# A change to a kernel

A Trainium2 kernel in raw Bass. Each change is traced through the code before it is run; then its result is given, and at the end why.

## The inputs

From the reference program:

~~~python
D_MODEL = 1024
BATCH = 1
SEQ = 256
DEPTH = 1
DEC_BATCH = 1
DEC_SEQ = 1024
PAST_LEN = 128
GRID_W = 64
HEAD_DIM = 64
N_Q_HEADS = 8
N_KV_HEADS = 2
ATTN_WIDTH = N_Q_HEADS * HEAD_DIM
KV_WIDTH = N_KV_HEADS * HEAD_DIM
Q_BLOCK = 128
ROPE_THETA = 10000.0
GLA_HEADS = 4
GLA_DK = 64
GLA_DV = 128
GLA_KW = GLA_HEADS * GLA_DK
GLA_VW = GLA_HEADS * GLA_DV
GLA_LOWRANK = 16
GLA_GATE_NORM = 16.0
GLA_CHUNK = 64
N_EXPERTS = 16
EXPERT_FF = 1024
EC_CAPACITY = 2
PLE_DIM = 256
NORM_EPS = 1e-6
IN_WIDTH = (ATTN_WIDTH + 2 * KV_WIDTH + 2 * GLA_KW + 2 * GLA_VW
            + 2 * GLA_LOWRANK + 2 * D_MODEL)
kernel_name = "hybrid_gqa_gla_ec_encoder"
_drawn_inputs = setup_inputs
def setup_inputs(seed: int = 0) -> dict:
    key = jax.random.key(seed)
    ks = jax.random.split(key, 32)
    f32 = jnp.float32
    nrm = lambda k, s, sc: jax.random.normal(k, s, f32) * sc
    gain = lambda k, s: 1.0 + 0.02 * jax.random.normal(k, s, f32)
    D = D_MODEL
    return {
        "x_prompt": nrm(ks[0], (BATCH, SEQ, D), 1.0),
        "x_sample": nrm(ks[1], (DEC_BATCH, DEC_SEQ, D), 1.0),
        "p_prompt": nrm(ks[2], (DEPTH, BATCH, SEQ, PLE_DIM), 1.0),
        "p_sample": nrm(ks[3], (DEPTH, DEC_BATCH, DEC_SEQ, PLE_DIM), 1.0),
        "g_mix": gain(ks[4], (DEPTH, D)),
        "w_in": nrm(ks[5], (DEPTH, D, IN_WIDTH), D ** -0.5),
        "q_norm": gain(ks[6], (DEPTH, HEAD_DIM)),
        "k_norm": gain(ks[7], (DEPTH, HEAD_DIM)),
        "w_af": nrm(ks[8], (DEPTH, GLA_LOWRANK, GLA_KW), GLA_LOWRANK ** -0.5),
        "b_af": nrm(ks[9], (DEPTH, GLA_KW), 0.1),
        "w_ab": nrm(ks[10], (DEPTH, GLA_LOWRANK, GLA_KW), GLA_LOWRANK ** -0.5),
        "b_ab": nrm(ks[11], (DEPTH, GLA_KW), 0.1),
        "gla_norm": gain(ks[12], (DEPTH, GLA_DV)),
        "w_attn_up": nrm(ks[13], (DEPTH, ATTN_WIDTH, D), ATTN_WIDTH ** -0.5),
        "w_gla_up": nrm(ks[14], (DEPTH, GLA_VW, D), GLA_VW ** -0.5),
        "w_out": nrm(ks[15], (DEPTH, D, D), D ** -0.5),
        "g_moe": gain(ks[16], (DEPTH, D)),
        "w_router": nrm(ks[17], (DEPTH, D, N_EXPERTS), D ** -0.5),
        "w_gate_e": nrm(ks[18], (DEPTH, N_EXPERTS, D, EXPERT_FF), D ** -0.5),
        "w_up_e": nrm(ks[19], (DEPTH, N_EXPERTS, D, EXPERT_FF), D ** -0.5),
        "w_down_e": nrm(ks[20], (DEPTH, N_EXPERTS, EXPERT_FF, D), EXPERT_FF ** -0.5),
        "g_ple": gain(ks[21], (DEPTH, D)),
        "w_ple_gate": nrm(ks[22], (DEPTH, D, D), D ** -0.5),
        "w_ple_proj": nrm(ks[23], (DEPTH, PLE_DIM, D), PLE_DIM ** -0.5),
        "g_final": gain(ks[24], (D,)),
    }
def setup_inputs(seed=0):
    import zlib
    import numpy as np
    out = dict(_drawn_inputs(seed))
    spreads = {}
    factors = {'g_mix': 3.544,
     'q_norm': 8.0,
     'k_norm': 8.0,
     'b_af': 4.315,
     'b_ab': 4.243,
     'gla_norm': 6.504,
     'g_moe': 3.565,
     'g_ple': 8.0,
     'g_final': 2.852}
    for name, (base, spread) in spreads.items():
        noise = np.random.default_rng([zlib.crc32(name.encode()), seed]).standard_normal(out[name].shape)
        drawn = base * np.exp(spread * noise) if base else spread * noise
        out[name] = __import__('jax').numpy.asarray(drawn.astype(out[name].dtype))
    for name, factor in factors.items():
        out[name] = (out[name] * factor).astype(out[name].dtype)
    return out
~~~

## The kernel

This version passes the check below. Parts that the changes do not touch are left out, as marked.

~~~python
from contextlib import ExitStack
import concourse.bass as bass
from concourse import mybir
ALU = mybir.AluOpType
ACT = mybir.ActivationFunctionType
F32 = mybir.dt.float32
F32R = mybir.dt.float32r
U32 = mybir.dt.uint32
I32 = mybir.dt.int32
AX = mybir.AxisListType
ds = bass.ds
P = 128
D = 1024
KT = D // P
N_SAMPLE, N_PROMPT = 1024, 256
T = N_SAMPLE + N_PROMPT
# ... lines 17 to 19 left out
HEADS, KV_HEADS, HD = 8, 2, 64
QKV_W = (HEADS + 2 * KV_HEADS) * HD
GLA_H, DK, DV, LORA, CHUNK = 4, 64, 128, 16, 64
# ... lines 23 to 25 left out
WB = 256
# ... lines 27 to 29 left out
MID_BLOCKS = 5
# ... lines 31 to 34 left out
E = 16
FF = 1024
CAP_S, CAP_P = 2 * N_SAMPLE // E, 2 * N_PROMPT // E
CAP = CAP_S + CAP_P
PLE = 256
CW = 256
# ... lines 41 to 44 left out
        self.sem, self.steps, self.at, self.i = sem, steps, 0, 0
    def turn(self, i):
        assert self.at in (0, self.steps), (self.at, self.steps)
        self.at, self.i = 0, i
    def step(self, ins):
        ins.then_inc(self.sem, 1)
        self.at += 1
# ... lines 52 to 56 left out
        self.nc, self.ctx, self.io = nc, ctx, io
        self.in_use, self.old = [], []
        self.ps = ctx.enter_context(nc.psum_tensor("ps", [P, 8, 512], F32))
        self.ident = ctx.enter_context(nc.sbuf_tensor("ident", [P, P], F32))
# ... lines 61 to 66 left out
    def bank(self, n, width=512):
# ... lines 68 to 71 left out
    def sems(self, name, n):
        return [self.sem(f"{name}{b}") for b in range(n)]
    def kept_sems(self, name, n):
        return [self.nc.alloc_semaphore(name=f"{name}{b}") for b in range(n)]
# ... lines 76 to 96 left out
class HeldWeights:
    def __init__(self, source):
        self.source = source.rearrange("(k p) n -> p k n", p=P)
        self.kt = self.source.shape[1]
    def place(self, core, mem, tag):
        self.hi, self.lo = (mem.enter_context(core.nc.sbuf_tensor(f"{tag}_{half}", [P, self.kt, D], F32R)) for half in ("hi", "lo"))
class Splitter:
    def __init__(self, core, tag, pieces):
        self.pieces = pieces
        self.loaded = core.kept_sems(f"{tag}_loaded", len(pieces))
        self.high_done, self.done = core.kept_sems(f"{tag}_split", 2)
    def load(self, eng, n):
        w, k, c, raw = self.pieces[n]
        eng.dma_start(raw, w.source[:, k, c]).then_inc(self.loaded[n], 16)
    def wait_piece(self, eng, n):
        eng.wait_ge(self.done, n + 1)
    def high(self, act, n):
        w, k, c, raw = self.pieces[n]
        act.wait_ge(self.loaded[n], 16)
        act.activation(w.hi[:, k, c], raw, ACT.Copy).then_inc(self.high_done, 1)
    def low(self, eng, n):
        w, k, c, raw = self.pieces[n]
        eng.wait_ge(self.high_done, n + 1)
        eng.tensor_tensor(w.lo[:, k, c], raw, w.hi[:, k, c].bitcast(F32), ALU.subtract).then_inc(self.done, 1)
    def wait(self, eng):
        eng.wait_ge(self.done, len(self.pieces))
def nth(first, i=0, per=0):
# ... lines 124 to 127 left out
        sb = lambda name, dt: [mem.enter_context(core.nc.sbuf_tensor(f"{name}{b}", [P, KT, WB], dt)) for b in range(2)]
        self.raw = mem.enter_context(core.nc.sbuf_tensor("w_raw", [P, KT, WB], F32))
        self.hi, self.lo = sb("w_hi", F32R), sb("w_lo", F32R)
        self.blocks = core.io["w_blk"]
        self.loaded, self.high_done, self.low_done, self.used = (core.kept_sems("w_" + x, 2) for x in "loaded high low used".split())
    def load(self, eng, block):
        n, b, use = block
        eng.wait_ge(self.low_done[1 - b], use + b)
        n = n if isinstance(n, int) else ds(n, 1)
        src = self.blocks[n:n + 1] if isinstance(n, int) else self.blocks[n]
        eng.dma_start(self.raw[:, :, :], src.rearrange("o p k c -> (o p) k c")).then_inc(self.loaded[b], 16)
    def high(self, act, block):
        _, b, use = block
        act.wait_ge(self.loaded[b], use * 16 + 16)
        act.wait_ge(self.used[b], use)
        act.activation(self.hi[b][:, :, :], self.raw[:, :, :], ACT.Copy).then_inc(self.high_done[b], 1)
    def low(self, eng, block):
        _, b, use = block
        eng.wait_ge(self.high_done[b], use + 1)
        eng.tensor_tensor(self.lo[b][:, :, :], self.raw[:, :, :], self.hi[b][:, :, :].bitcast(F32),
                          ALU.subtract).then_inc(self.low_done[b], 1)
    def ready(self, pe, block):
        _, b, use = block
        pe.wait_ge(self.low_done[b], use + 1)
def stage_norm_and_token_major(core, ah, al, ring):
    nc, io = core.nc, core.io
    with ExitStack() as mem:
        sb = lambda name, shape, dt=F32: mem.enter_context(nc.sbuf_tensor(name, shape, dt))
# ... lines 156 to 160 left out
        SLOTS = 5
# ... lines 162 to 172 left out
        done = core.sems("tm_done", SLOTS)
        read = core.sems("tm_read", SLOTS)
# ... lines 175 to 228 left out
            def turn(t):
                act.wait_ge(tr_done, t + 1)
                act.activation(ah[:, :, tokens(t)], turned, ACT.Copy).then_inc(hi_done, 1)
            def product(m):
                (n, t), s, use = order[m], m % SLOTS, m // SLOTS
                if t < NT - 1:
                    act.wait_ge(done[s], signals(m) + 1)
                else:
                    act.wait_ge(ring.used[n % 2], n // 2 + 1)
                act.wait_ge(stored[s], use * 16)
                act.activation(out[:, s, :], core.bank(s, WB), ACT.Copy).then_inc(read[s], 1)
# ... lines 240 to 255 left out
            def turn(t):
                dve.wait_ge(hi_done, t + 1)
                dve.tensor_tensor(al[:, :, tokens(t)], turned, ah[:, :, tokens(t)].bitcast(F32), ALU.subtract).then_inc(lo_done, 1)
# ... lines 259 to 261 left out
            def product(m):
                (n, t), s, use = order[m], m % SLOTS, m // SLOTS
                pool.wait_ge(read[s], use + 1)
                pool.dma_start(core.tm[n, t], out[:, s, :]).then_inc(stored[s], 16)
# ... lines 266 to 270 left out
            def turn(t):
                if t == 0:
                    pe.wait_ge(s_const, 32)
                pe.wait_ge(xn_done[t % 2], t // 2 + 1)
                pe.wait_ge(lo_done, t)
                for k in range(KT):
                    last = pe.transpose(turned[:, k, :], xn[:, t % 2, k * P:(k + 1) * P], core.ident[:, :])
                last.then_inc(tr_done, 1)
# ... lines 279 to 290 left out
    nc, io = core.nc, core.io
# ... lines 292 to 295 left out
        sb = lambda name, shape, dt=F32: mem.enter_context(nc.sbuf_tensor(name, shape, dt))
# ... lines 297 to 319 left out
        PASSES = (MID_BLOCKS - 1) // 2
# ... lines 321 to 448 left out
def stage_attention(core, ah, al, ring, qt, kt, v):
    nc = core.nc
    ROUNDS = KV_HEADS
    with core.stage_memory() as mem:
        sb = lambda name, shape, dt=F32: mem.enter_context(nc.sbuf_tensor(name, shape, dt))
        fm_out = sb("a_fm_out", [P, 2, T])
        qs = sb("a_qs", [P, 2, T])
        ks = sb("a_ks", [P, T])
# ... lines 457 to 460 left out
        at = sb("a_at", [P, T])
# ... lines 462 to 465 left out
        JB, CH = GATE_BLOCKS // ROUNDS, len(CHUNKS_512)
        groups = [(j, t, c) for j in range(JB) for t in range(2) for c in range(CH)]
# ... lines 468 to 490 left out
        g_done = core.sem("a_g_done")
# ... lines 492 to 684 left out
def stage_gla(core, split_up):
    nc, io = core.nc, core.io
    HP, NCH = GLA_HP, T // CHUNK
    SEAM = N_SAMPLE // CHUNK
    FLAT = HP * T
    with core.stage_memory() as mem:
        sb = lambda name, shape, dt=F32: mem.enter_context(nc.sbuf_tensor(name, shape, dt))
# ... lines 692 to 722 left out
        ps = core.ps
        TWOS = PAIRS // 2
        TWO = [(a, h) for a in range(2) for h in range(GLA_H)]
        slot = lambda bank, a, h: ps[:, bank, (2 * a + h // 2) * P:(2 * a + h // 2 + 1) * P]
# ... lines 727 to 731 left out
        S = {n: core.sem("g_s_" + n) for n in names.split()}
# ... lines 733 to 928 left out
            def gather(l, twos):
                for n in twos:
                    use = l * TWOS + n
                    dve.wait_ge(S["lvl_mm"], use + 1)
                    for par in range(2):
                        dve.copy_predicated(att[:, 2 * n:2 * n + 2, par::2, :],
                                            mask[:, l, :].unsqueeze(1).unsqueeze(1).broadcast_to((P, 2, 2, P)),
                                            spread(2 * (use % 2) + par)).then_inc(S["lvl_read"], 1)
# ... lines 937 to 1000 left out
        def _(pool):
# ... lines 1002 to 1012 left out
            first = chunks(bb)[:, :, 0:1].broadcast_to((P, HP * NCH, CHUNK))
# ... lines 1014 to 1021 left out
def stage_merge(core, top, w_up, split_up, early):
    nc, io = core.nc, core.io
    with core.stage_memory() as mem:
        sb = lambda name, shape, dt=F32: mem.enter_context(nc.sbuf_tensor(name, shape, dt))
# ... lines 1026 to 1028 left out
        split_up.pieces = [piece[:3] + (places[(0, 1, 2, 1)[n]],) for n, piece in enumerate(split_up.pieces)]
# ... lines 1030 to 1035 left out
        place = lambda n: places[n].rearrange("p k c -> p (k c)")
# ... lines 1037 to 1048 left out
        S = one("const first_x_in xh xl mlo gate")
        S["x_in"] = core.kept_sems("m_s_x_in", 1)[0]
        S2 = two("up prod sum mhi out x1 sq ms rt xn tr xt rt_mm nmax ex aff aff_tr aff_out")
# ... lines 1052 to 1055 left out
        ps = core.ps
# ... lines 1057 to 1060 left out
        FT = KT
# ... lines 1062 to 1092 left out
        def _(pool):
# ... lines 1094 to 1099 left out
            def store(c):
                for b in range(2):
                    rows = ds(c * CW + b * P, P)
# ... lines 1103 to 1123 left out
        def walk(split, up, tail, out, late, loop):
# ... lines 1125 to 1143 left out
        def _(pe):
            def split(c):
                pass
            def up(c, fts=range(FT)):
                pe.wait_ge(S["xl"], c + 1)
                for ft in fts:
# ... lines 1150 to 1152 left out
                    cols = slice(ft * P, (ft + 1) * P)
# ... lines 1154 to 1159 left out
            def out(c):
                split_out.wait(pe)
                for b in range(2):
# ... lines 1163 to 1165 left out
                    for n in range(2):
                        for k in range(KT):
                            rows, cols = slice(b * P, (b + 1) * P), slice(n * 512, (n + 1) * 512)
# ... lines 1169 to 1191 left out
        def _(act):
            def gate(c, ft):
# ... lines 1194 to 1196 left out
            def split(c):
# ... lines 1198 to 1241 left out
        def _(dve):
            def split(c):
                if isinstance(c, int) and c == 0:
                    split_up.low(dve, 0)
                dve.wait_ge(S["xh"], c + 1)
                dve.tensor_tensor(xl[:, :, :], x[:, :, :], xh[:, :, :].bitcast(F32), ALU.subtract).then_inc(S["xl"], 1)
                if first_pass(c):
                    split_up.low(dve, 1)
                    split_up.low(dve, 2)
# ... lines 1251 to 1267 left out
            def low(c, ft):
                b, use = ft % 2, c * (FT // 2) + ft // 2
                dve.wait_ge(S2["mhi"][b], use + 1)
                dve.tensor_tensor(ml[:, ft, :], gates[:, ft % GS, 0, :], mh[:, ft, :].bitcast(F32), ALU.subtract).then_inc(S["mlo"], 1)
# ... lines 1272 to 1305 left out
class TopK:
    def __init__(self, core, mem, aff):
        sb = lambda name, shape, dt=F32: mem.enter_context(core.nc.sbuf_tensor(name, shape, dt))
        self.core, self.aff = core, aff
        self.val = sb("t_val", [E, CAP])
        self.pos = sb("t_pos", [E, CAP], U32)
        self.chain = Chain(core.kept_sems("t_chain", 1)[0], 0)
        self.rounds = [(slice(0, N_SAMPLE), n) for n in range(0, CAP_S, 8)] + [(slice(N_SAMPLE, T), n) for n in range(CAP_S, CAP, 8)]
        self.at = 0
        self.tr_done, self.done = core.kept_sems("t_done", 2)
    def place_results(self, core, mem):
        sb = lambda name, shape, dt=F32: mem.enter_context(core.nc.sbuf_tensor(name, shape, dt))
        self.posf = sb("t_posf", [E, CAP])
        self.idx = (sb("idx_s", [CAP_S, E], U32), sb("idx_p", [CAP_P, E], U32))
        self.gate = (sb("gate_s", [CAP_S, E]), sb("gate_p", [CAP_P, E]))
# ... lines 1321 to 1327 left out
    def rest(self, dve):
        link = lambda ins: self.chain.link(dve, ins)
        val, pos, posf, ps = self.val, self.pos, self.posf, self.core.ps
# ... lines 1331 to 1337 left out
        dve.tensor_copy(self.gate[1][:, :], ps[0:CAP_P, 3, 0:E]).then_inc(self.done, 1)
        dve.wait_ge(self.done, 1)
    def tensor(self, pe):
        pe.wait_ge(self.chain.sem, 3 * (CAP // 8) + 2)
        i16, ps = self.core.ident[0:E, 0:E], self.core.ps
        pe.transpose(ps[:, 0, 0:E], self.posf[:, 0:CAP_S], i16)
# ... lines 1344 to 1399 stand in the diff
                pool.wait_ge(S["x_tr"], e * XG)
                for g, size, _ in groups:
                    pool.tensor_copy(at_get[g][:, :], idx[g][:, ds(e, 1)]).then_inc(S["get_ready"], 1)
                pool.wait_ge(S["get_ready"], e * 2 + 2)
                for g, size, _ in groups:
                    pool.nop(nofuse=True)
                    pool.indirect_dma_start(rows[g][:, :], None, core.xm, bass.IndirectOffsetOnAxis(ap=at_get[g][:, 0:1], axis=0)
                                            ).then_inc(S["rows_in"], 16)
            def add(e):
                pool.wait_ge(S["added"], e * 32)
# ... lines 1410 to 1558 stand in the diff
        x = sb("l_x", [P, 2, D])
        xn = sb("l_xn", [P, 2, D])
        g1, g2 = sb("l_gain", [P, D]), sb("l_gain_final", [P, D])
        p = sb("l_p", [P, 2, PLE])
        AT = KT + PT
        th, tl = sb("l_th", [P, 2, AT, P], F32R), sb("l_tl", [P, 2, AT, P], F32R)
# ... lines 1565 to 1570 stand in the diff
        c2 = [Chain(core.sem(f"l_chain_b{b}"), 1 + NEWTON) for b in range(2)]
        ps = core.ps
        tbanks = [range(0, 4), range(4, 8), range(8, AT)]
        H = NT // 2
        block = mem.enter_context(nc.Block())
        def walk(norm, turn, gate, proj, close, loop):
# ... lines 1577 to 1596 left out
        def _(sp):
            def load(i, b):
                rows = ds(i * 2 * P + b * P, P)
                sp.wait_ge(S2["res"][b], i)
                sp.wait_ge(S2["tr"][b], i)
                sp.dma_start(x[:, b, :], core.x_res[rows, :]).then_inc(S2["x_in"][b], 16)
                sp.dma_start(p[:, b, :], io["p"][rows, :]).then_inc(S2["x_in"][b], 16)
            def store(i, b):
# ... lines 1605 to 1610 stand in the diff
            with sp.Fori(0, H - 1) as i:
                for b in range(2):
                    load(i + 1, b)
# ... lines 1614 to 1619 left out
        def _(pe):
            def turn(i, b):
                pe.wait_ge(S2["xn"][b], i + 1)
                pe.wait_ge(S2["lo"][1 - b], i + b)
                for n, ks in enumerate(tbanks):
                    for k in ks:
                        src = xn[:, b, k * P:(k + 1) * P] if k < KT else p[:, b, (k - KT) * P:(k - KT + 1) * P]
                        last = pe.transpose(ps[:, n, (k - ks[0]) * P:(k - ks[0] + 1) * P], src, core.ident[:, :])
                last.then_inc(S2["tr"][b], 1)
            def product(b, first, w, bank):
                for half in range(2):
                    cols = slice(half * 512, (half + 1) * 512)
                    for k in range(w.kt):
                        last = split3(pe, ps[:, bank + half, :], (th[:, b, first + k, :], tl[:, b, first + k, :]),
                                      (w.hi[:, k, cols], w.lo[:, k, cols]), k == 0, k == w.kt - 1)
                return last
            def gate(i, b):
                pe.wait_ge(S2["lo"][b], i + 1)
# ... lines 1638 to 1643 stand in the diff
        @block.scalar
        def _(act):
            def norm(i, b):
                act.wait_ge(S2["x_in"][b], i * 32 + 32)
                act.activation(sig[:, b, :], x[:, b, :], ACT.Square, accum_out=st[:, b, 0:1]).then_inc(S2["sq"][b], 1)
                act.wait_ge(S2["ms"][b], i + 1)
                act.activation(st[:, b, 2:3], st[:, b, 1:2], ACT.Sqrt).then_inc(S2["rt"][b], 1)
            def turn(i, b):
                act.wait_ge(S2["tr"][b], i + 1)
                act.wait_ge(S2["proj"][b], i)
                for n, ks in enumerate(tbanks):
# ... lines 1655 to 1660 stand in the diff
                act.activation(sig[:, b, :].rearrange("p (a n) -> p a n", a=2), ps[:, 3:5, :], ACT.Sigmoid).then_inc(S2["sig"][b], 1)
            def close(i, b):
                act.wait_ge(S2["res"][b], i + 1)
                act.activation(sig[:, b, :], y[:, b, :], ACT.Square, accum_out=st[:, b, 4:5]).then_inc(S2["sq2"][b], 1)
# ... lines 1665 to 1668 left out
        def _(dve):
            dve.wait_ge(S["const"], 32)
            def rstd(i, b, chain, at, ms, rt, sq):
                s = lambda n: st[:, b, at + n:at + n + 1]
                dve.wait_ge(S2[sq][b], i + 1)
                dve.tensor_scalar(s(1), s(0), 1.0 / D, EPS, ALU.mult, ALU.add).then_inc(S2[ms][b], 1)
# ... lines 1675 to 1683 left out
            def turn(i, b):
                dve.wait_ge(S2["hi"][b], i + 1)
                for n, ks in enumerate(tbanks):
                    t = slice(ks[0], ks[0] + len(ks))
# ... lines 1688 to 1693 stand in the diff
                dve.wait_ge(S2["proj"][b], i + 1)
                dve.wait_ge(S2["out"][b], i * 16)
                dve.tensor_tensor(halves(y), halves(sig), ps[:, 5:7, :], ALU.mult).then_inc(S2["mul"][b], 1)
                dve.wait_ge(S2["mul"][b], i + 1)
                dve.tensor_tensor(y[:, b, :], y[:, b, :], x[:, b, :], ALU.add).then_inc(S2["res"][b], 1)
# ... lines 1699 to 1701 left out
def program(nc, io, stages=None):
    with ExitStack() as ctx:
        core = Core(nc, ctx, io)
# ... lines 1705 to 1715 left out
        with ExitStack() as tail_mem:
            aff_hidden = tail_mem.enter_context(nc.sbuf_tensor("aff_hidden", [P, T], F32))
            top = TopK(core, tail_mem, aff_hidden[0:E, :])
            with ExitStack() as early_mem:
                early = early_mem.enter_context(nc.sbuf_tensor("early", [P, KT, WB], F32))
                w_up = HeldWeights(io["w_up"])
                split_up = Splitter(core, "m_up", [(w_up, slice(0, KT), slice(c * WB, (c + 1) * WB), early[:, :, :])
                                                   for c in range(D // WB)])
                stage_gla(core, split_up)
# ... lines 1725 to 1734 stand in the diff
    out = {"ident": np.eye(P, dtype=np.float32)}
    out["x"] = np.concatenate([w["x_sample"][0], w["x_prompt"][0]])
    out["g_mix"] = w["g_mix"][0]
    for name in ("q_norm", "k_norm", "w_router", "w_gate_e", "w_up_e", "w_down_e", "w_out", "w_ple_gate", "w_ple_proj",
# ... lines 1739 to 1766 left out
    cols = np.concatenate([qkv, lv, lq_lk, lr, lora, pad, gates], axis=1)
    out["w_blk"] = np.ascontiguousarray(cols.reshape(KT, P, W_BLOCKS, WB).transpose(2, 1, 0, 3))
    return out
def kernel(**inputs):
# ... lines 1771 to 1775 left out
    io = {n[3:]: nc.dram_tensor(n, a.shape, mybir.dt.from_np(a.dtype), kind="ExternalInput").ap() for n, a in arrays.items()}
    io["out"] = nc.dram_tensor("out", (T, D), F32, kind="ExternalOutput").ap()
# ... lines 1778 to 1780 left out
~~~

## The check

Each version is built for the chip and then run in the instruction-level simulator with its race detector on. The run must end, and the outputs must be finite and agree with the reference within bounds. A version can fail by a data race, a semaphore race, a deadlock, NaN or inf, wrong values, a read of memory that it has not written, or a refusal by the build. The simulator fills memory that was never written with NaN and refuses most reads of bytes that still belong to an earlier tile. The race detector takes semaphore waits and drains, with what follows from them, as order. Queue order serves between TensorE's matmuls and transposes, except in the row-tile case below; on another engine it does not order a compute instruction's write after an earlier compute instruction's read, whatever the distance. It also counts as data races, when nothing orders them, two engines on one PSUM bank and 32-partition quadrant, reads included; two matmuls from different row tiles of one tiling mode into one bank and quadrant; and two Pool instructions in which different Q7 cores both read or both write the same 16 partitions, the cores being counted from each operand's start partition. A wait on an engine's compute instruction covers its earlier compute instructions. Most reads of SBUF or PSUM bytes last written under another tensor's name are refused, padding included.

## Change 1, to the kernel above

~~~diff
--- before.py
+++ after.py
@@ -1344,56 +1344,77 @@
         pe.transpose(ps[0:CAP_P, 1, 0:E], self.posf[:, CAP_S:CAP], i16)
         pe.transpose(ps[:, 2, 0:E], self.val[:, 0:CAP_S], i16)
         pe.transpose(ps[0:CAP_P, 3, 0:E], self.val[:, CAP_S:CAP], i16).then_inc(self.tr_done, 1)
-def stage_experts(core, top, spare, ahead, w_mem):
+def stage_experts(core, top, spare, w_ahead, w_mem):
     nc, io = core.nc, core.io
     FB = FF // WB
     FT, DT = FF // P, D // P
+    HL, HALF_N = 2 * CAP, 256
     groups = ((0, CAP_S, 0), (1, CAP_P, CAP_S))
-    for tag, w in zip(("w_ple_gate", "w_ple_proj"), ahead):
-        w.place(core, w_mem, tag)
+    w_ahead.place(core, w_mem, "w_ple_gate")
     with core.stage_memory() as mem:
         sb = lambda name, shape, dt=F32: mem.enter_context(nc.sbuf_tensor(name, shape, dt))
         top.place_results(core, mem)
         idx, gate = top.idx, top.gate
-        w_gu = [sb(f"e_w_gu{n}", [P, 2, KT, WB]) for n in range(FB)]
-        w_d = [sb(f"e_w_d{n}", [P, KT, WB]) for n in range(FB)]
+        RING, BLOCKS = 4, 3 * FB
+        PASSES = BLOCKS // RING
+        raw = [sb(f"e_raw{n}", [P, KT, WB]) for n in range(RING)]
+        w_hi = [sb(f"e_w_hi{n}", [P, KT, WB], F32R) for n in range(RING)]
+        w_lo = [sb(f"e_w_lo{n}", [P, KT, WB], F32R) for n in range(RING)]
         rows = [sb("e_rows_s", [CAP_S, D]), sb("e_rows_p", [CAP_P, D])]
-        x = sb("e_x", [P, KT, CAP])
-        h = spare[:, :].rearrange("p (k c) -> p k c", c=CAP)
-        sig = sb("e_sig", [P, 2, CAP])
+        x = sb("e_x", [P, KT, HL], F32R)
+        h = sb("e_h", [P, KT, HL], F32R)
         yt = sb("e_yt", [P, 2, CAP])
         y = [sb("e_y_s", [CAP_S, D]), sb("e_y_p", [CAP_P, D])]
         at_get = [sb("e_at_get_s", [CAP_S, 1], U32), sb("e_at_get_p", [CAP_P, 1], U32)]
         at_put = [sb("e_at_put_s", [CAP_S, 1], U32), sb("e_at_put_p", [CAP_P, 1], U32)]
-        gu_in, gu_used = core.sems("e_gu_in", FB), core.sems("e_gu_used", FB)
-        d_in, d_used = core.sems("e_d_in", FB), core.sems("e_d_used", FB)
-        names = "get_ready rows_in x_tr x_read put_ready added y_tr y_read"
+        g_sum, sig, u_sum, hidden = (spare[:, n * 2 * CAP:(n + 1) * 2 * CAP].rearrange("p (b c) -> p b c", b=2) for n in range(4))
+        loaded, high_done, low_done, used = (core.sems("e_w_" + n, RING) for n in "loaded high low used".split())
+        names = "get_ready x_tr x_hi x_lo put_ready y_tr y_read g_done u_done dn_done"
         S = {n: core.sem("e_s_" + n) for n in names.split()}
-        S2 = {n: core.sems("e_s_" + n, 2) for n in "gu sig silu hid dn dn_read".split()}
-        w_gate, w_proj = ahead
-        splitter = Splitter(core, "e_ahead", [(w_gate, slice(0, KT), slice(n * WB, (n + 1) * WB), w_d[n][:, :, :]) for n in range(FB)]
-                            + [(w_proj, slice(k, k + 1), slice(0, D), (rows, y)[k][0][:, :].rearrange("p (o c) -> p o c", o=1))
-                               for k in range(2)])
+        S["rows_in"], S["added"] = core.kept_sems("e_s_dma", 2)
+        S2 = {n: core.sems("e_s_" + n, 2) for n in "g_copy u_copy dn_copy g_sum u_sum sig silu hid h_hi h_lo dn_read".split()}
+        splitter = Splitter(core, "e_ahead", [(w_ahead, slice(0, KT), slice(n * WB, (n + 1) * WB), raw[n][:, :, :]) for n in range(RING)])
         ps = core.ps
+        X_BANK, Y_BANK, QUARTER = 6, 7, D // 4
         x_groups = ((0, range(0, 3)), (2, range(3, 6)), (4, range(6, 8)))
         XG = len(x_groups)
-        x_bank = lambda n: n % 2
-        UP_AT = 256
+        x_group_after = {at: n for n, (at, _) in enumerate(x_groups)}
+        PAIRS_W = BLOCKS // 2
+        block_use = lambda e, j: (j % RING, e * PASSES + j // RING)
         block = mem.enter_context(nc.Block())
+        def walk(split, turn, hidden_pair, down_pair, loop):
+            def expert(e, more):
+                for q in range(PAIRS_W):
+                    nxt = (e, q + 1) if q + 1 < PAIRS_W else (e + 1, 0)
+                    step = (lambda n: split(nxt[0], 2 * nxt[1] + n)) if q + 1 < PAIRS_W or more else (lambda n: None)
+                    if q < FB:
+                        hidden_pair(e, q, step)
+                    else:
+                        down_pair(e, q - FB, step, more)
+            split(0, 0)
+            split(0, 1)
+            for n in range(XG):
+                turn(0, n)
+            with loop(0, E - 1) as e:
+                expert(e, True)
+            expert(E - 1, False)
         @block.sync
         def _(sp):
-            cols = lambda w, e, n: w[ds(e, 1), :, n * WB:(n + 1) * WB].rearrange("o (k p) c -> (o p) k c", p=P)
-            for n in range(len(splitter.pieces)):
+            for n in range(RING):
                 splitter.load(sp, n)
+            splitter.wait(sp)
             with sp.Fori(0, E) as e:
-                for n in range(FB):
-                    sp.wait_ge(gu_used[n], e)
-                    for m, w in enumerate(("w_gate_e", "w_up_e")):
-                        sp.dma_start(w_gu[n][:, m, :, :], cols(io[w], e, n)).then_inc(gu_in[n], 16)
-                splitter.wait(sp)
-                for n in range(FB):
-                    sp.wait_ge(d_used[n], e)
-                    sp.dma_start(w_d[n][:, :, :], cols(io["w_down_e"], e, n)).then_inc(d_in[n], 16)
+                for j in range(BLOCKS):
+                    slot, use = block_use(e, j)
+                    w, n = (("w_gate_e", "w_up_e")[j % 2], j // 2) if j < 2 * FB else ("w_down_e", j - 2 * FB)
+                    sp.wait_ge(low_done[slot], use)
+                    sp.dma_start(raw[slot][:, :, :], io[w][ds(e, 1), :, n * WB:(n + 1) * WB].rearrange("o (k p) c -> (o p) k c", p=P)
+                                 ).then_inc(loaded[slot], 16)
+        def split_low(eng, e, j):
+            slot, use = block_use(e, j)
+            eng.wait_ge(high_done[slot], use + 1)
+            eng.tensor_tensor(w_lo[slot][:, :, :], raw[slot][:, :, :], w_hi[slot][:, :, :].bitcast(F32),
+                              ALU.subtract).then_inc(low_done[slot], 1)
         @block.gpsimd
         def _(pool):
             def gather(e):
@@ -1410,149 +1431,213 @@
                 for g, size, _ in groups:
                     pool.tensor_copy(at_put[g][:, :], idx[g][:, ds(e, 1)]).then_inc(S["put_ready"], 1)
                 pool.wait_ge(S["put_ready"], e * 2 + 2)
-                pool.wait_ge(S["y_read"], e * 4 + 4)
+                pool.wait_ge(S["y_read"], e * 8 + 8)
                 for g, size, _ in groups:
                     pool.nop(nofuse=True)
                     pool.indirect_dma_start(core.x_res, bass.IndirectOffsetOnAxis(ap=at_put[g][:, 0:1], axis=0), y[g][:, :], None,
                                             compute_op=ALU.add).then_inc(S["added"], 16)
             core.clear_old(pool)
-            for n in range(len(splitter.pieces)):
+            for n in range(RING):
                 splitter.low(pool, n)
-            splitter.wait(pool)
+            def lows(e, first, last):
+                for j in range(first, last, 2):
+                    split_low(pool, e, j)
+            split_low(pool, 0, 1)
             pool.wait_ge(top.done, 1)
             gather(0)
-            with pool.Fori(0, E - 1) as e:
+            lows(0, 3, 6)
+            gather(1)
+            lows(0, 7, BLOCKS)
+            with pool.Fori(1, E - 1) as e:
+                lows(e, 1, 4)
+                add(e - 1)
+                lows(e, 5, 6)
                 gather(e + 1)
-                add(e)
+                lows(e, 7, BLOCKS)
+            lows(E - 1, 1, 4)
+            add(E - 2)
+            lows(E - 1, 5, BLOCKS)
             add(E - 1)
             pool.wait_ge(S["added"], 32 * E)
         @block.tensor
         def _(pe):
             top.tensor(pe)
+            def product(bank, slot, cols, src, before=lambda k: None):
+                for k in range(KT):
+                    before(k)
+                    high = (ps[:, bank, 0:HL], w_hi[slot][:, k, cols], src[:, k, :])
+                    low = (ps[:, bank, 0:HALF_N], w_lo[slot][:, k, cols], src[:, k, 0:HALF_N])
+                    for out, w, r in (high, low) if k == 0 else (low, high):
+                        last = pe.matmul(out, w, r, start=(k == 0 and w is high[1]), stop=(k == KT - 1 and w is high[1]))
+                return last
             def turn(e, n):
                 pe.wait_ge(S["rows_in"], e * 32 + 32)
-                pe.wait_ge(S["x_read"], e * XG + max(n - 1, 0) if n < 2 else e * XG + 1)
-                for k in x_groups[n][1]:
+                pe.wait_ge(S["x_lo"], e * XG + n)
+                ks = x_groups[n][1]
+                for k in ks:
                     for g, size, first in groups:
-                        o = (k - x_groups[n][1][0]) * CAP + first
-                        last = pe.transpose(ps[:, x_bank(n), o:o + size], rows[g][:, k * P:(k + 1) * P], core.ident[0:size, 0:size])
+                        o = (k - ks[0]) * CAP + first
+                        last = pe.transpose(ps[:, X_BANK, o:o + size], rows[g][:, k * P:(k + 1) * P], core.ident[0:size, 0:size])
                 last.then_inc(S["x_tr"], 1)
-            def gate_up(e):
-                pe.wait_ge(S["x_read"], e * XG + XG)
-                for ft in range(FT):
-                    b, n = ft % 2, ft // 2
-                    if b == 0:
-                        pe.wait_ge(gu_in[n], e * 32 + 32)
-                    pe.wait_ge(S2["hid"][b], e * (FT // 2) + ft // 2)
-                    cols = slice((ft % 2) * P, (ft % 2 + 1) * P)
-                    for m, at in ((0, 0), (1, UP_AT)):
-                        for k in range(KT):
-                            last = pe.matmul(ps[:, 3 + b, at:at + CAP], w_gu[n][:, m, k, cols], x[:, k, :], start=(k == 0),
-                                             stop=(k == KT - 1))
-                    last.then_inc(S2["gu"][b], 1) if b == 0 else last.then_inc(gu_used[n], 1)
+            def hidden_pair(e, q, step):
+                if q == 0:
+                    pe.wait_ge(S["x_lo"], e * XG + XG)
+                for half in range(2):
+                    ft = 2 * q + half
+                    for m, (done, read) in enumerate((("g_done", "g_sum"), ("u_done", "u_sum"))):
+                        slot, use = block_use(e, 2 * q + m)
+                        if half == 0:
+                            pe.wait_ge(low_done[slot], use + 1)
+                        pe.wait_ge(S2[read][half], e * (FT // 2) + q)
+                        last = product(2 * m + half, slot, slice(half * P, (half + 1) * P), x)
+                        last.then_inc(used[slot] if half else S[done], 1)
             def turn_back(e, dt):
-                b = dt % 2
-                pe.wait_ge(S2["dn_read"][b], e * (DT // 2) + dt // 2 + 1)
-                half, o = dt // 4, (dt % 4) * P
-                if dt % 4 == 0:
-                    pe.wait_ge(S["y_read"], e * 4 + half * 2)
-                pe.transpose(ps[:, 2, o:o + P], yt[:, b, 0:CAP_S], core.ident[:, :])
-                last = pe.transpose(ps[0:CAP_P, 5, o:o + P], yt[:, b, CAP_S:CAP], core.ident[:, :])
-                if dt % 4 == 3:
+                pe.wait_ge(S2["dn_read"][dt % 2], e * (DT // 2) + dt // 2 + 1)
+                if dt % 2 == 0:
+                    pe.wait_ge(S["y_read"], e * 8 + dt)
+                o = (dt % 2) * P
+                pe.transpose(ps[:, Y_BANK, o:o + P], yt[:, dt % 2, 0:CAP_S], core.ident[:, :])
+                last = pe.transpose(ps[0:CAP_P, Y_BANK, QUARTER + o:QUARTER + o + P], yt[:, dt % 2, CAP_S:CAP], core.ident[:, :])
+                if dt % 2:
                     last.then_inc(S["y_tr"], 1)
-            def down(e, then):
-                for dt in range(DT):
-                    b, n = dt % 2, dt // 2
-                    if b == 0:
-                        pe.wait_ge(d_in[n], e * 16 + 16)
-                    pe.wait_ge(S2["dn_read"][b], e * (DT // 2) + dt // 2)
-                    for k in range(KT):
-                        if dt == 0 and k >= KT - 2:
-                            pe.wait_ge(S2["hid"][k % 2], e * (FT // 2) + FT // 2)
-                        last = pe.matmul(ps[:, 6 + b, 0:CAP], w_d[n][:, k, b * P:(b + 1) * P], h[:, k, :], start=(k == 0),
-                                         stop=(k == KT - 1))
-                    last.then_inc(S2["dn"][b], 1) if b == 0 else last.then_inc(d_used[n], 1)
-                    then(dt)
+            def down_pair(e, q, step, more):
+                for dt in range(4 * q, 4 * q + 4):
+                    half = dt % 2
+                    slot, use = block_use(e, 2 * FB + dt // 2)
+                    if half == 0:
+                        pe.wait_ge(low_done[slot], use + 1)
+                    pe.wait_ge(S2["dn_read"][half], e * (DT // 2) + dt // 2)
+                    def before(k):
+                        if dt == 0:
+                            if k == 0:
+                                for b in range(2):
+                                    pe.wait_ge(S2["h_lo"][b], e * (FT // 2) + FT // 2 - 1)
+                            if k >= KT - 2:
+                                pe.wait_ge(S2["h_lo"][k % 2], e * (FT // 2) + FT // 2)
+                    last = product(4 + half, slot, slice(half * P, (half + 1) * P), h, before)
+                    last.then_inc(used[slot] if half else S["dn_done"], 1)
+                    if more and dt in x_group_after:
+                        turn(e + 1, x_group_after[dt])
                     if dt:
                         turn_back(e, dt - 1)
-                turn_back(e, DT - 1)
-            def turn_next(e):
-                def after(dt):
-                    for n, (at, _) in enumerate(x_groups):
-                        if dt == at:
-                            turn(e + 1, n)
-                return after
+                if q == 1:
+                    turn_back(e, DT - 1)
             pe.wait_ge(top.done, 1)
-            for n in range(XG):
-                turn(0, n)
-            with pe.Fori(0, E - 1) as e:
-                gate_up(e)
-                down(e, turn_next(e))
-            gate_up(E - 1)
-            down(E - 1, lambda dt: None)
-        def gu_done(eng, e, ft):
-            if ft % 2 == 0:
-                eng.wait_ge(S2["gu"][0], e * (FT // 2) + ft // 2 + 1)
+            walk(lambda e, j: None, turn, hidden_pair, down_pair, pe.Fori)
+        def part_done(eng, e, j, half, even):
+            slot, use = block_use(e, j)
+            if half:
+                eng.wait_ge(used[slot], use + 1)
             else:
-                eng.wait_ge(gu_used[ft // 2], e + 1)
+                eng.wait_ge(S[even], e * FB + (j // 2 if j < 2 * FB else j - 2 * FB) + 1)
         @block.scalar
         def _(act):
-            for n in range(len(splitter.pieces)):
+            for n in range(RING):
                 splitter.high(act, n)
+            def split(e, j):
+                slot, use = block_use(e, j)
+                act.wait_ge(loaded[slot], use * 16 + 16)
+                act.wait_ge(used[slot], use)
+                act.activation(w_hi[slot][:, :, :], raw[slot][:, :, :], ACT.Copy).then_inc(high_done[slot], 1)
             def read_turned(e, n):
                 ks = x_groups[n][1]
                 act.wait_ge(S["x_tr"], e * XG + n + 1)
-                act.activation(x[:, ks[0]:ks[0] + len(ks), :], ps[:, x_bank(n), 0:len(ks) * CAP].rearrange("p (k c) -> p k c", c=CAP),
-                               ACT.Copy).then_inc(S["x_read"], 1)
-            def hidden(e):
-                for ft in range(FT):
-                    b = ft % 2
-                    gu_done(act, e, ft)
-                    act.wait_ge(S2["hid"][b], e * (FT // 2) + ft // 2)
-                    act.activation(sig[:, b, :], ps[:, 3 + b, 0:CAP], ACT.Sigmoid).then_inc(S2["sig"][b], 1)
-            def down(e, then):
-                for dt in range(DT):
-                    b = dt % 2
-                    if b == 0:
-                        act.wait_ge(S2["dn"][0], e * (DT // 2) + dt // 2 + 1)
-                    else:
-                        act.wait_ge(d_used[dt // 2], e + 1)
-                    act.activation(yt[:, b, :], ps[:, 6 + b, 0:CAP], ACT.Copy).then_inc(S2["dn_read"][b], 1)
-                    then(dt)
-            def read_next(e):
-                def after(dt):
-                    for n, (at, _) in enumerate(x_groups):
-                        if dt == at:
-                            read_turned(e + 1, n)
-                return after
-            for n in range(XG):
-                read_turned(0, n)
-            with act.Fori(0, E - 1) as e:
-                hidden(e)
-                down(e, read_next(e))
-            hidden(E - 1)
-            down(E - 1, lambda dt: None)
+                act.activation(x[:, ks[0]:ks[0] + len(ks), 0:CAP], ps[:, X_BANK, 0:len(ks) * CAP].rearrange("p (k c) -> p k c", c=CAP),
+                               ACT.Copy).then_inc(S["x_hi"], 1)
+            def copy_half(out, bank):
+                return act.activation(out, ps[:, bank, CAP:HL], ACT.Copy)
+            def high_of(e, ft):
+                act.wait_ge(S2["hid"][ft % 2], e * (FT // 2) + ft // 2 + 1)
+                if ft == 0:
+                    act.wait_ge(used[FB - 1], e * PASSES)
+                act.activation(h[:, ft, 0:CAP], hidden[:, ft % 2, :], ACT.Copy).then_inc(S2["h_hi"][ft % 2], 1)
+            def hidden_pair(e, q, step):
+                for half in range(2):
+                    ft = 2 * q + half
+                    use = e * (FT // 2) + q
+                    part_done(act, e, 2 * q, half, "g_done")
+                    act.wait_ge(S2["hid"][half], use)
+                    copy_half(g_sum[:, half, :], half).then_inc(S2["g_copy"][half], 1)
+                    if ft:
+                        high_of(e, ft - 1)
+                    act.wait_ge(S2["g_sum"][half], use + 1)
+                    act.activation(sig[:, half, :], g_sum[:, half, :], ACT.Sigmoid).then_inc(S2["sig"][half], 1)
+                    step(half)
+                    part_done(act, e, 2 * q + 1, half, "u_done")
+                    copy_half(u_sum[:, half, :], 2 + half).then_inc(S2["u_copy"][half], 1)
+                if q == FB - 1:
+                    high_of(e, FT - 1)
+            def down_pair(e, q, step, more):
+                for dt in range(4 * q, 4 * q + 4):
+                    part_done(act, e, 2 * FB + dt // 2, dt % 2, "dn_done")
+                    copy_half(yt[:, dt % 2, :], 4 + dt % 2).then_inc(S2["dn_copy"][dt % 2], 1)
+                    if dt % 4 < 2:
+                        step(dt % 4)
+                    if more and dt in x_group_after:
+                        read_turned(e + 1, x_group_after[dt])
+            walk(split, read_turned, hidden_pair, down_pair, act.Fori)
         @block.vector
         def _(dve):
             top.rest(dve)
             splitter.wait(dve)
-            with dve.Fori(0, E) as e:
-                for ft in range(FT):
-                    b = ft % 2
-                    dve.wait_ge(S2["sig"][b], e * (FT // 2) + ft // 2 + 1)
-                    dve.tensor_tensor(sig[:, b, :], ps[:, 3 + b, 0:CAP], sig[:, b, :], ALU.mult).then_inc(S2["silu"][b], 1)
-                    dve.wait_ge(S2["silu"][b], e * (FT // 2) + ft // 2 + 1)
-                    if ft == 0:
-                        dve.wait_ge(d_used[FB - 1], e)
-                    dve.tensor_tensor(h[:, ft, :], ps[:, 3 + b, UP_AT:UP_AT + CAP], sig[:, b, :], ALU.mult).then_inc(S2["hid"][b], 1)
-                dve.wait_ge(S["added"], e * 32)
-                for half in range(2):
-                    dve.wait_ge(S["y_tr"], e * 2 + half + 1)
-                    for g, size, _ in groups:
-                        dve.tensor_scalar(y[g][:, half * 512:(half + 1) * 512], ps[0:size, (2, 5)[g], :], gate[g][:, ds(e, 1)], None,
-                                          ALU.mult).then_inc(S["y_read"], 1)
-def stage_ple(core, w_gate, w_proj):
+            def split(e, j):
+                if j % 2 == 0:
+                    split_low(dve, e, j)
+            def read_turned(e, n):
+                ks = x_groups[n][1]
+                dve.wait_ge(S["x_hi"], e * XG + n + 1)
+                to = slice(ks[0], ks[0] + len(ks))
+                dve.tensor_tensor(x[:, to, CAP:HL], ps[:, X_BANK, 0:len(ks) * CAP].rearrange("p (k c) -> p k c", c=CAP),
+                                  x[:, to, 0:CAP].bitcast(F32), ALU.subtract).then_inc(S["x_lo"], 1)
+            def low_of(e, ft):
+                dve.wait_ge(S2["h_hi"][ft % 2], e * (FT // 2) + ft // 2 + 1)
+                dve.tensor_tensor(h[:, ft, CAP:HL], hidden[:, ft % 2, :], h[:, ft, 0:CAP].bitcast(F32), ALU.subtract
+                                  ).then_inc(S2["h_lo"][ft % 2], 1)
+            def add_halves(out, bank):
+                return dve.tensor_tensor(out, ps[:, bank, 0:CAP], out, ALU.add)
+            def hidden_pair(e, q, step):
+                for b in range(2):
+                    ft, use = 2 * q + b, e * (FT // 2) + q
+                    dve.wait_ge(S2["g_copy"][b], use + 1)
+                    add_halves(g_sum[:, b, :], b).then_inc(S2["g_sum"][b], 1)
+                    if ft:
+                        low_of(e, ft - 1)
+                    dve.wait_ge(S2["sig"][b], use + 1)
+                    dve.tensor_tensor(sig[:, b, :], g_sum[:, b, :], sig[:, b, :], ALU.mult).then_inc(S2["silu"][b], 1)
+                    dve.wait_ge(S2["u_copy"][b], use + 1)
+                    add_halves(u_sum[:, b, :], 2 + b).then_inc(S2["u_sum"][b], 1)
+                    dve.wait_ge(S2["silu"][b], use + 1)
+                    dve.wait_ge(S2["u_sum"][b], use + 1)
+                    dve.wait_ge(S2["h_lo"][b], use)
+                    dve.tensor_tensor(hidden[:, b, :], u_sum[:, b, :], sig[:, b, :], ALU.mult).then_inc(S2["hid"][b], 1)
+                    step(b)
+                if q == FB - 1:
+                    low_of(e, FT - 1)
+            def scale_back(e, quarter):
+                dve.wait_ge(S["y_tr"], e * 4 + quarter + 1)
+                for g, size, _ in groups:
+                    dve.tensor_scalar(y[g][:, quarter * QUARTER:(quarter + 1) * QUARTER],
+                                      ps[0:size, Y_BANK, g * QUARTER:(g + 1) * QUARTER], gate[g][:, ds(e, 1) if not isinstance(e, int) else slice(e, e + 1)],
+                                      None, ALU.mult).then_inc(S["y_read"], 1)
+            def down_pair(e, q, step, more):
+                if q == 0:
+                    dve.wait_ge(S["added"], e * 32)
+                for dt in range(4 * q, 4 * q + 4):
+                    b = dt % 2
+                    dve.wait_ge(S2["dn_copy"][b], e * (DT // 2) + dt // 2 + 1)
+                    add_halves(yt[:, b, :], 4 + b).then_inc(S2["dn_read"][b], 1)
+                    if dt % 4 < 2:
+                        step(dt % 4)
+                    if more and dt in x_group_after:
+                        read_turned(e + 1, x_group_after[dt])
+                    if dt >= 3 and dt % 2:
+                        scale_back(e, (dt - 3) // 2)
+                if q == 1:
+                    scale_back(e, 3)
+            walk(split, read_turned, hidden_pair, down_pair, dve.Fori)
+def stage_ple(core, w_gate):
     nc, io = core.nc, core.io
+    w_proj = HeldWeights(io["w_ple_proj"])
     PT = PLE // P
     with ExitStack() as mem:
         sb = lambda name, shape, dt=F32: mem.enter_context(nc.sbuf_tensor(name, shape, dt))
@@ -1565,6 +1650,8 @@
         sig = sb("l_sig", [P, 2, D])
         y = sb("l_y", [P, 2, D])
         st = sb("l_stat", [P, 2, 8])
+        w_proj.place(core, mem, "w_ple_proj")
+        split_proj = Splitter(core, "l_proj", [(w_proj, slice(0, PT), slice(0, D), y[:, :, :])])
         S = {"const": core.sem("l_s_const")}
         S2 = {n: core.sems("l_s_" + n, 2) for n in "x_in sq ms rt xn tr hi lo gate proj sig mul res sq2 ms2 rt2 y out".split()}
         c1 = [Chain(core.sem(f"l_chain_a{b}"), 1 + NEWTON) for b in range(2)]
@@ -1605,6 +1692,7 @@
                 sp.wait_ge(S2["y"][b], i + 1)
                 sp.dma_start(io["out"][ds(i * 2 * P + b * P, P), :], y[:, b, :]).then_inc(S2["out"][b], 16)
             load(0, 0)
+            split_proj.load(sp, 0)
             sp.dma_start(g1[:, :], io["g_ple"].partition_broadcast(P)).then_inc(S["const"], 16)
             load(0, 1)
             sp.dma_start(g2[:, :], io["g_final"].partition_broadcast(P)).then_inc(S["const"], 16)
@@ -1638,6 +1726,7 @@
                 pe.wait_ge(S2["sig"][1 - b], i + b)
                 product(b, 0, w_gate, 3).then_inc(S2["gate"][b], 1)
             def proj(i, b):
+                split_proj.wait(pe)
                 pe.wait_ge(S2["mul"][1 - b], i + b)
                 product(b, KT, w_proj, 5).then_inc(S2["proj"][b], 1)
             walk(skip, turn, gate, proj, skip, pe.Fori)
@@ -1655,6 +1744,8 @@
                     ins = act.activation(th[:, b, ks[0]:ks[0] + len(ks), :],
                                          ps[:, n, 0:len(ks) * P].rearrange("p (k c) -> p k c", c=P), ACT.Copy)
                 ins.then_inc(S2["hi"][b], 1)
+                if isinstance(i, int) and (i, b) == (0, 0):
+                    split_proj.high(act, 0)
             def gate(i, b):
                 act.wait_ge(S2["gate"][b], i + 1)
                 act.wait_ge(S2["rt"][b], i + 1)
@@ -1688,6 +1779,8 @@
                     ins = dve.tensor_tensor(tl[:, b, t, :], ps[:, n, 0:len(ks) * P].rearrange("p (k c) -> p k c", c=P),
                                             th[:, b, t, :].bitcast(F32), ALU.subtract)
                 ins.then_inc(S2["lo"][b], 1)
+                if isinstance(i, int) and (i, b) == (0, 0):
+                    split_proj.low(dve, 0)
             def close(i, b):
                 halves = lambda a: a[:, b, :].rearrange("p (a n) -> p a n", a=2)
                 dve.wait_ge(S2["sig"][b], i + 1)
@@ -1725,10 +1818,10 @@
                 core.release_old()
                 stage_merge(core, top, w_up, split_up, early)
                 core.release_old()
-            ahead = HeldWeights(io["w_ple_gate"]), HeldWeights(io["w_ple_proj"])
-            stage_experts(core, top, aff_hidden, ahead, tail_mem)
+            w_ple_gate = HeldWeights(io["w_ple_gate"])
+            stage_experts(core, top, aff_hidden, w_ple_gate, tail_mem)
             core.release_old()
-            stage_ple(core, *ahead)
+            stage_ple(core, w_ple_gate)
 def host_inputs(**a):
     import numpy as np
     w = {k: np.asarray(v) for k, v in a.items()}
~~~

### Trace

1. The hunks, in order.
- `stage_experts` setup: one `w_ahead`; ring of four `raw`/`w_hi`/`w_lo`; `x`, `h` become [P, 8, 320] F32R; `spare` is cut into `g_sum`, `sig`, `u_sum`, `hidden`; new semaphores and `walk`.
- SP: one 12-block load stream per expert.
- Pool: odd blocks' low parts, `gather` and `add` reordered, `y_read` counts 8 per expert.
- PE: split products in banks 0-5, bank 6 for x, bank 7 for y.
- ACT and DVE: halves added, splits of x and h.
- `stage_ple`: w_proj placed and split there, raw data in `y`.
- `program`: one held weight passed on.

2. Space. CAP = 128+32 = 160, HL = 320. The old big buffers were `w_gu` 65536 + `w_d` 32768 = 98304 B; the new ring is 3×4×8192 = 98304 B. `x` grows 5120 B, `h` adds 10240 B, old `sig` frees 1280 B, and w_proj's two halves free 16384 B. The net is −2304 B, so the passing version bounds it. In `stage_ple` the 16384 B return at the same total. The four spare views take 4×320 = 1280 = T columns exactly.

3. Arithmetic of `product`. `high` multiplies w_hi by [hi|lo] over 320 columns; `low` multiplies w_lo by columns 0:256, thus hi plus 96 columns of lo. Does the surplus spoil a value? It adds w_lo·x_lo to columns 160..255, a true part of the product, and `add_halves` sums 0:160 with 160:320. At k=0 high comes first with `start`; at k=7 high comes last with `stop`. The start clears a bank × quadrants, as the Trainium skill's PSUM page states, and each bank holds one group. Moving width 320 ≤ 512; both operands are F32R, written as F32R by ACT Copy or the DVE/Pool subtract.

4. Weight ring. Block j has slot j%4 and use e*3+j//4. For j=0 of e=0: SP waits `low_done[0]>=0`, ACT waits loaded 16 and used 0, DVE waits high_done 1, PE waits low_done 1. For j=4: SP waits low_done[0]>=1, ACT loaded 32 and `used[0]>=1`. For e=15, j=11: slot 3, use 47. Can SP overwrite `raw` during ACT's read? low waits high_done, and SP waits low_done. Can w_lo be overwritten under PE? low waits high_done, which ACT raises after `used>=use`. Even slots always belong to DVE and odd to Pool, so each low_done has one producer. The splitter's use of `raw` ends before `splitter.wait(sp)`.

5. Is a split late enough to deadlock? During pair q ACT splits 2q+2 and 2q+3, which need `used` of 2q−2 and 2q−1, consumed in pair q−1. Pair 5 splits the next expert's 0 and 1, which need blocks 8 and 9, consumed at dt 1 and 3. Pool's order for e=0 is 1, gather 0, 3, 5, gather 1, 7, 9, 11. gather(1) waits `x_tr>=3`, met by turns 0..2 before any hidden pair. A middle trip e=7 is 1, 3, add(6), 5, gather(8), 7, 9, 11; gather(8) waits x_tr ≥ 24, reached in expert 6's down phase. add(6) waits y_read ≥ 56, which expert 6's end gives. After the loop come 1, 3, add(14), 5..11, add(15). Every odd block appears once and in order, so no cycle here.

6. Hidden phase. ACT at ft copies g, waits hid for ft−1 in `high_of`, waits g_sum, makes sig, splits, copies u. DVE at ft adds g, waits h_hi of ft−1, waits sig, waits u_copy, writes hidden. Does `high_of(ft-1)` wait on something behind ACT? hid of ft−1 needs u_copy of ft−1, issued one iteration earlier. DVE's wait for h_hi of ft−1 follows its own g_sum, and ACT's `high_of` precedes its g_sum wait; no circle.

7. Reuse there. `g_sum`, `u_sum` and `sig` are rewritten by ACT only after `hid[half]>=use`, which follows DVE's last read. `hidden` is rewritten after `h_lo[b]>=use`, which follows both ACT's and DVE's reads. DVE's own write-after-read is thus covered by a wait. `h` is rewritten from ft=0 after `used[3]>=e*3`, the previous expert's block 11; DVE's low half follows h_hi. PE reads h at dt=0 after h_lo ≥ 4e+3 for both parities (ft 0..5), then ≥ 4e+4 for k=6 and 7.

8. PSUM. Bank 0: ACT reads 160:320, then g_copy, then DVE reads 0:160, then g_sum, for which PE waits `e*4+q`. Bank 1 follows the same shape through g_sum, banks 2-3 and 4-5 through u_sum and dn_read. Bank 6: PE writes group n after x_lo ≥ 3e+n; ACT reads, raises x_hi, then DVE reads; 3×160 = 480 columns fit. TopK's use of banks 0-3 ends before PE's `pe.wait_ge(top.done, 1)`, and ACT's first write into `spare` follows PE products, hence TopK's reads of aff.

9. Bank 7. turn_back(2) waits y_read ≥ 8e+2, given by scale_back(0) at DVE's dt=3, which waits y_tr ≥ 4e+1 from turn_back(1), issued after product 2. turn_back(4) and (6) need scale_back(1) and (2) at dt 5 and 7, whose y_tr come from turn_back(3) and (5). scale_back(3) follows turn_back(7). Could the two transposes into one bank be different row tiles? Both contract over 128 rows of `yt`, so both use the whole row extent. No collision.

10. `yt[b]` is rewritten by ACT with no y-side wait. Does PE still read it? turn_back(dt−2) is issued after product dt−1 and before product dt; `part_done` waits a PE instruction after it, and matmuls complete in program order per the Trainium skill's TensorE page. That closes it, also for dt=0 of the next expert.

11. x across experts. ACT overwrites x for e+1 at dt 0, 2, 4 after x_tr, whose transposes follow all hidden products of e. PE's next hidden pair waits x_lo ≥ 3(e+1)+3. `rows` is refilled after x_tr; gather(e)'s 32 arrive only after PE has passed its earlier rows_in waits, so no increments mix.

12. y and adds. DVE writes y after `added>=32e`; for e=1 that is add(0), which Pool issues after blocks 1 and 3. add(e) first waits added ≥ 32e, so accumulates to the same x_res rows do not overlap. For e=15, y_read ≥ 128 is reached by 16×8 increments.

13. Operands. `add_halves` and the x subtract take one PSUM and one SBUF input; Pool's subtract touches SBUF only; the PSUM-fed scale writes SBUF. `scale_back` uses a slice for the integer e.

14. `stage_ple`. SP loads y from w_ple_proj; ACT's high and DVE's low read it; PE's `split_proj.wait(pe)` precedes the first proj. DVE first writes y in close after `proj[b]>=1`, so after done. The split fires only if `turn` gets the integer (0, 0); that `walk` body is left out. SP's peeled `load(0, 0)` fits a peeled first turn, but the lines are not printed, so a stall there stays possible. The gate halves were completed in `stage_experts`: PE's first product depends on SP's loads after `splitter.wait(sp)`.

15. Weighing: no fault was found. The riskiest new access is ACT's rewrite of `yt[b]`, closed by `part_done`, which covers the preceding turn_back. Next is the shared weight ring, closed by `act.wait_ge(used[slot], use)`. The remaining doubt is the unseen peeling in `stage_ple`, which would hang if absent. The forecast is a pass.

Verdict before the run: it passes the check (chance of passing: 82 in 100).

### Result

The version passed the check.

## Why change 1 passed

A near version deadlocked:

~~~text
DeadlockException: Deadlock detected!
simulate(): machine quiescent with 13 timeline(s) still parked — deadlock:
  Core 0: PE waits for PL, PL waits for ACT, ACT waits for PE.
  The program has branches, so an instruction said to be still to come may never run.
  Core 0: PE is stuck at I-10219 (EventSemaphore, just before kernel.py:1478): e_s_dma0 (Sem201) is 0 and must be >= 32. PL I-10060 (DMACopy, kernel.py:1425) would add 16, but comes 6 instructions after I-10051, where PL is stuck; 5 more instructions would add to it.
  Core 0: PL is stuck at I-10051 (TensorTensor, kernel.py:1414): e_w_high1 (Sem169) is 0 and must be >= 1. ACT I-11234 (Activation, kernel.py:1541) would add 1, bu
~~~

From that version to this one:

~~~diff
--- before.py
+++ after.py
@@ -1383,5 +1383,5 @@
         block_use = lambda e, j: (j % RING, e * PASSES + j // RING)
         block = mem.enter_context(nc.Block())
-        def walk(split, hidden_pair, down_pair, loop):
+        def walk(split, turn, hidden_pair, down_pair, loop):
             def expert(e, more):
                 for q in range(PAIRS_W):
@@ -1394,4 +1394,6 @@
             split(0, 0)
             split(0, 1)
+            for n in range(XG):
+                turn(0, n)
             with loop(0, E - 1) as e:
                 expert(e, True)
@@ -1522,7 +1524,5 @@
                     turn_back(e, DT - 1)
             pe.wait_ge(top.done, 1)
-            for n in range(XG):
-                turn(0, n)
-            walk(lambda e, j: None, hidden_pair, down_pair, pe.Fori)
+            walk(lambda e, j: None, turn, hidden_pair, down_pair, pe.Fori)
         def part_done(eng, e, j, half, even):
             slot, use = block_use(e, j)
@@ -1576,7 +1576,5 @@
                     if more and dt in x_group_after:
                         read_turned(e + 1, x_group_after[dt])
-            for n in range(XG):
-                read_turned(0, n)
-            walk(split, hidden_pair, down_pair, act.Fori)
+            walk(split, read_turned, hidden_pair, down_pair, act.Fori)
         @block.vector
         def _(dve):
@@ -1637,7 +1635,5 @@
                 if q == 1:
                     scale_back(e, 3)
-            for n in range(XG):
-                read_turned(0, n)
-            walk(split, hidden_pair, down_pair, dve.Fori)
+            walk(split, read_turned, hidden_pair, down_pair, dve.Fori)
 def stage_ple(core, w_gate):
     nc, io = core.nc, core.io
~~~

The version holds most narrowly at the start of `walk`, where the order of the first splits and the first turns decides whether three engines can start. `walk` runs `split(0, 0)` and `split(0, 1)` first, then `for n in range(XG): turn(0, n)`.

On ACT this puts the Copy that raises `high_done[1]` ahead of `read_turned(0, n)`, which waits for PE's `x_tr`. Pool issues `split_low(pool, 0, 1)` before `gather(0)`, and that split waits `eng.wait_ge(high_done[slot], use + 1)`. So ACT's splits need only `loaded` (and `used` at 0), Pool then gathers, PE's `rows_in` wait of 32 is met, and `x_tr` frees ACT.

The near version ran `read_turned(0, n)` before calling `walk`. Its message shows the circle: PE stuck at `e_s_dma0` (0, needs 32), Pool stuck at `e_w_high1` (0, needs 1) ahead of the gather's DMACopy, ACT waiting for PE. The ACT instruction that would add 1 is the block-1 split, which the removed lines put behind the `x_tr` wait. The deciding rule is that the queues of ACT and Pool are strictly in order, as the Trainium skill's PSUM page states, so a wait holds everything issued behind it; the message says the same of the DMACopy, which "comes 6 instructions after I-10051, where PL is stuck".

On a chip. No chip run of this version is shown, and a pass in the simulator leaves that open.

The trace in hindsight. The forecast was right. Steps 4 and 5 carry it: step 4 takes block 0 through `loaded` and `used`, and step 5 lists Pool's order "1, gather 0, 3, 5, gather 1". Neither says that ACT's `split(0, 1)` must precede `read_turned(0, n)`; step 5's "so no cycle here" tests later `used` and `x_tr` waits, not the circle at the start.

Step 12 says add(0) is one "which Pool issues after blocks 1 and 3"; those are expert 1's blocks, as `lows(e, 1, 4)` with e=1 gives, so the words stand.

Step 14 rested on the left-out `walk` of `stage_ple`; the pass settles that its first-turn split fires, and that doubt closes.

To carry over. When a change makes one engine's first gather wait on another engine's weight split, check at the prologue that the splitting engine issues that split before any wait that depends on the gathered rows.
